# A change to a kernel

A Trainium2 kernel in raw Bass. Each change is traced through the code before it is run; then its result is given, and at the end why.

## The inputs

From the reference program:

~~~python
D_MODEL = 2048
BATCH = 1
SEQ = 256
DEPTH = 1
D_MIX = D_MODEL
D_RNN = D_MIX // 2
RNN_BLOCKS = 16
RNN_BLOCK = D_RNN // RNN_BLOCKS
CONV_WIDTH = 4
LRU_C = 8.0
MLA_HEADS = 8
QK_NOPE = 128
QK_ROPE = 64
V_HEAD = 128
D_ATT = MLA_HEADS * V_HEAD
Q_LORA = 512
KV_LORA = 512
ROPE_THETA = 10000.0
Q_BLOCK = 128
EPS = 1e-6
IN_SPLITS = (D_RNN, D_RNN, Q_LORA, KV_LORA, QK_ROPE, D_ATT)
D_IN = D_RNN + D_RNN + Q_LORA + KV_LORA + QK_ROPE + D_ATT
ADA_SCALE = 0.5
DEPTH_2 = 2
CHUNK = 64
N_A_LAYERS = DEPTH_2 // 2
N_B_LAYERS = DEPTH_2 - N_A_LAYERS
HEAD_DIM = 128
A_HEADS = D_MODEL // (2 * HEAD_DIM)
A_QK_WIDTH = A_HEADS * 2 * HEAD_DIM
A_V_WIDTH = A_HEADS * 2 * HEAD_DIM
B_HEADS = D_MODEL // HEAD_DIM
B_WIDTH = B_HEADS * HEAD_DIM
ROT_DIM = HEAD_DIM // 4
ROPE_THETA_2 = 500000.0
D_FF = 256 * ((8 * D_MODEL // 3 + 255) // 256)
CONV_WIDTH_2 = 3
_drawn_inputs = setup_inputs
def setup_inputs(seed=0):
    out = dict(first_inputs(seed))
    for name, value in second_inputs(seed + 1).items():
        if name != "x":
            out[name + "_2"] = value
    return out
def setup_inputs(seed=0):
    import zlib
    import numpy as np
    out = dict(_drawn_inputs(seed))
    spreads = {}
    factors = {'conv_b': 4.911,
     'b_rg_a': 25.26,
     'b_rg_x': 8.0,
     'q_a_norm': 8.0,
     'kv_a_norm': 8.0,
     'q_norm_nope': 8.0,
     'q_norm_rope': 8.0,
     'k_norm_nope': 8.0,
     'k_norm_rope': 8.0,
     'ffn_norm_g_2': 3.305,
     'a_q_norm_g_2': 3.837,
     'a_k_norm_g_2': 4.109,
     'a_lambda_k2_2': 44.482,
     'a_subln_g_2': 3.412,
     'kv_norm_g_2': 16.426,
     'ffn_conv_b_2': 8.0}
    for name, (base, spread) in spreads.items():
        noise = np.random.default_rng([zlib.crc32(name.encode()), seed]).standard_normal(out[name].shape)
        drawn = base * np.exp(spread * noise) if base else spread * noise
        out[name] = __import__('jax').numpy.asarray(drawn.astype(out[name].dtype))
    for name, factor in factors.items():
        out[name] = (out[name] * factor).astype(out[name].dtype)
    return out
~~~

## The kernel

This version passes the check below. Parts that the changes do not touch are left out, as marked.

~~~python
from contextlib import ExitStack, contextmanager
import numpy as np
import concourse.bass as bass
from concourse import mybir
F32 = mybir.dt.float32
F32R = mybir.dt.float32r
BF16 = mybir.dt.bfloat16
I32 = mybir.dt.int32
ALU = mybir.AluOpType
ACT = mybir.ActivationFunctionType
AX_X = mybir.AxisListType.X
LN_EXP = "natural_log_exp_and_others"
P = 128
TOK = 256
D = 2048
KT = D // P
# ... lines 17 to 26 left out
ROT = HD // 4
# ... lines 28 to 37 left out
TWO_PI = 2 * float(np.pi)
TWO_PI_PARTS = [6.28125, 253 * 2.0 ** -17, 85 * 2.0 ** -24]
TWO_PI_PARTS.append(TWO_PI - sum(TWO_PI_PARTS))
PI_BELOW, HALF_PI = 3.1415925, float(np.pi) / 2
ROUND = 1.5 * 2 ** 23
UK = 4
# ... lines 44 to 49 stand in the diff
U_PAIRS = [("nope", g) for g in range(4)] + [("rope", g) for g in range(2)] \
    + [("knope", g) for g in range(4)] + [("v", g) for g in range(4)]
N_U, N_GA = len(U_PAIRS), 16
QUARTER_AT = [4, 16, 28]
XR_AT = 40
U_AT = XR_AT + 4
# ... lines 56 to 114 left out
class Tally:
    def __init__(self, sem):
        self.sem, self.n, self.turn, self.per = sem, 0, None, 0
    def now(self):
        return self.n if self.turn is None else self.turn * self.per + self.n
    def next(self, k=1):
        self.n += k
        return self.sem, self.now()
    def one(self):
        self.n += 1
        return self.sem, 1
SEMAPHORES = [
    "const_in", "vec_in", "x_in", "pos_in", "rgw_in",
    "hi_ready", "unit_used", "acc_read",
    "sq_ready", "sums_ready", "sums_read", "rs_ready",
# ... lines 130 to 134 left out
class Tallies:
    def __init__(self, sems):
        (self.const_in, self.vec_in, self.x_in, self.pos_in, self.rgw_in,
         self.hi_ready, self.unit_used, self.acc_read,
         self.sq_ready, self.sums_ready, self.sums_read, self.rs_ready,
# ... lines 140 to 145 left out
         self.dve_step, self.act_step, self.store0, self.store1, *slots) = [Tally(s) for s in sems]
        self.raw_in, self.unit_split = slots[:RING], slots[RING:]
        self.all = [self.const_in, self.vec_in, self.x_in, self.pos_in, self.rgw_in,
                    self.hi_ready, self.unit_used, self.acc_read,
                    self.sq_ready, self.sums_ready, self.sums_read, self.rs_ready,
# ... lines 151 to 156 left out
                    self.gate_used, self.gate_summed, self.dve_step, self.act_step, self.store0, self.store1, *slots]
    @contextmanager
    def turns(self, eng, count, **per):
        names = SEMAPHORES + [f"{name}{s}" for name in ("raw_in", "unit_split") for s in range(RING)]
        with eng.Fori(0, count) as i:
            start = [t.n for t in self.all]
            for t, name in zip(self.all, names):
                t.turn, t.per = i, per.get(name, 0)
            yield i
            moved = {name: t.n - n for name, t, n in zip(names, self.all, start) if t.n != n}
            assert moved == {k: v for k, v in per.items() if v}, f"a turn moves {moved}"
            for t, n in zip(self.all, start):
                t.n, t.turn = n + t.per * count, None
def splits(units):
    return {f"unit_split{s}": units // RING for s in range(RING)}
# ... lines 172 to 178 stand in the diff
    def __init__(self, sems):
# ... lines 180 to 189 stand in the diff
UNIT = 64
FIRST_SLOT = 2
WEIGHTS_STEP, MOVING_STEP = 160, 64
UNITS = 32 + 96 + 32 + 2 * (2 * 88 + 2 * 48) + 96 + 32
def vector_loads(t):
    for name, rows in VEC_ROWS[1:]:
        at = VEC[name]
# ... lines 197 to 207 left out
        yield at // P, (at % P, rows, 0), src
    for first, src in ((VEC_CONV_W, t["ffn_conv_w_2"].rearrange("l j (f p) -> (l j f) p", p=P)),
                       (VEC_CONV_B, t["ffn_conv_b_2"].rearrange("l (f p) -> (l f) p", p=P))):
        done, rows = 0, src.shape[0]
        while done < rows:
            n = min(rows - done, P - (first + done) % P)
            yield (first + done) // P, ((first + done) % P, n, 0), src[done:done + n, :]
            done += n
def program(nc, t, out, consts):
    ctx = ExitStack()
    with ctx:
        sems = [ctx.enter_context(nc.semaphore(n)) for n in SEMAPHORES]
        sems += [ctx.enter_context(nc.semaphore(f"{name}{s}")) for name in ("raw_in", "unit_split") for s in range(RING)]
# ... lines 221 to 223 left out
        def sb(name, shape, dt=F32):
            return ctx.enter_context(nc.sbuf_tensor(name, [P, *shape], dt))
# ... lines 226 to 235 left out
        cst = sb("cst", [C_COLS * P + 2])
        ones = sb("ones", [P])
# ... lines 238 to 245 left out
        small = sb("small", [48])
        S = [sb(f"S{e}", [2, TOK]) for e in range(2)]
# ... lines 248 to 273 left out
        aring = nc.alloc_sbuf_tensor_at("aring", [P, ADA_RING, 1024], F32, offset=base)
        qx = nc.alloc_sbuf_tensor_at("qx", [P, LT, TOK], F32, offset=base)
        kvx = nc.alloc_sbuf_tensor_at("kvx", [P, LT, TOK], F32, offset=base + LT * TOK * 4)
        xc = nc.alloc_sbuf_tensor_at("xc", [P, 4, 2, TOK], F32, offset=base + 8 * TOK * 4)
        ri = nc.alloc_sbuf_tensor_at("ri", [P, 4, 2, 2 * TOK], F32, offset=base + 16 * TOK * 4)
        o = Overlay("pro_", tail)
# ... lines 280 to 286 stand in the diff
        pT1 = [o(f"pT{e}", [3 * P]) for e in range(2)]
        qn, kn = o("qn", [8, TOK]), o("kn", [8, TOK])
        v1 = o("v", [2, HEADS * V_DIM])
        qpe = o("qpe", [4, TOK])
        ssq = sb("ssq", [2, TOK])
# ... lines 292 to 311 left out
        sums = ctx.enter_context(nc.psum_tensor("sums", [P, 512], F32))
        scores = ctx.enter_context(nc.psum_tensor("scores", [P, 512], F32))
        turned = ctx.enter_context(nc.psum_tensor("turned", [P, 512], F32))
        mixed = ctx.enter_context(nc.psum_tensor("mixed", [P, 512], F32))
        def const(n, rows=P, cols=P):
            return cst[0:rows, n * P:n * P + cols]
        ident = const(C_IDENT)
        def bank(b):
# ... lines 320 to 329 left out
        def two(bank):
            return bank[:, :].rearrange("p (a b) -> p a b", a=2)
        block = ctx.enter_context(nc.Block())
        @block.sync
        def _(sp):
            T = Tallies(sems)
            F = FirstBlock(first_sems)
            unit = [FIRST_SLOT]
            def load(*pieces):
                s = unit[0] % RING
                if unit[0] < RING + FIRST_SLOT:
                    sp.wait_ge(T.gate_used.sem, GATE_LOADS - RING + s + 1)
                else:
                    sp.wait_ge(*T.unit_split[s].next())
                unit[0] += 1
                for to, src in pieces:
                    sp.dma_start(to(raw[:, s, :]), src).then_inc(T.raw_in[s].sem, UNIT // len(pieces))
            def tiles(w, row, cols, rows=UK):
                return w[row:row + rows * P, cols].rearrange("(k p) n -> p k n", p=P)
            def whole(slot):
                return slot.rearrange("p (k n) -> p k n", k=UK)
            def pair(w, cols, blocks=KT, row=0):
                for k in range(0, blocks, UK):
                    n = min(UK, blocks - k)
                    load((lambda slot, n=n: slot[:, 0:n * 256].rearrange("p (k n) -> p k n", k=n),
                          tiles(w, row + k * P, cols, n)))
            sp.dma_start(packs[0:KT, 0, :], t["c"].rearrange("l (f p) -> (l f) p", p=P)).then_inc(T.c_in.sem, 16)
            sp.dma_start(cst[:, :], consts).then_inc(T.const_in.sem, 16)
            sp.dma_start(xrow[:, :, :], t["x"][0].rearrange("(m p) d -> p m d", p=P)).then_inc(T.x_in.sem, 16)
            ada_loads, one_units, gate_loads = [0], [0], [0]
            w_ada, w_in = t["w_ada"][0], t["w_in"][0]
            def ada_load(part, r):
                n = ada_loads[0]
# ... lines 363 to 369 stand in the diff
            def one_load(*pieces):
                n = one_units[0]
                one_units[0] += 1
                if ONE_FREE[n]:
                    sp.wait_ge(F.w1_used.sem, ONE_FREE[n])
                for to, src in pieces:
                    sp.dma_start(to(n), src).then_inc(F.w1_in[n % ONE_RING].sem, UNIT // len(pieces))
            def lora_load(k):
                rows = w_in[k * P:(k + 1) * P, :]
                one_load((lambda n: lora_rows(n)[:, 0:LORA_COLS - ROPE], rows[:, QC:KR + ROPE]),
                         (lambda n: lora_rows(n)[:, LORA_COLS - ROPE:LORA_COLS], rows[:, KR:KR + ROPE]))
# ... lines 381 to 384 left out
            def gate_load():
                n = gate_loads[0]
                gate_loads[0] += 1
                if n >= RING:
                    sp.wait_ge(T.gate_used.sem, n - RING + 1)
                r, c = n % KT, 2 * D + (n // KT) * GATE_COLS
                sp.dma_start(raw[:, n % RING, :], w_ada[r * P:(r + 1) * P, c:c + GATE_COLS])\
# ... lines 392 to 401 left out
            sp.dma_start(positions[:, 0, :], t["positions"].to_broadcast([P, TOK])).then_inc(T.pos_in.sem, 16)
            sp.dma_start(positions[:, 1, :], t["positions_2"].to_broadcast([P, TOK])).then_inc(T.pos_in.sem, 16)
# ... lines 404 to 426 left out
            sp.wait_ge(F.rgw_zeroed.sem, 1)
# ... lines 428 to 484 left out
        def _(pool):
            F = FirstBlock(first_sems)
            for k0, kn in ADA_PARTS:
                pool.memset(ada[:, 2 * P * k0:2 * P * (k0 + kn)], 0.0).then_inc(F.zeroed.sem, 1)
            pool.wait_ge(F.turned_ready.sem, 1 + KT // 4 + 1)
            pool.memset(rgw[:, :, :, :], 0.0).then_inc(F.rgw_zeroed.sem, 1)
        @block.tensor
        def _(pe):
            T = Tallies(sems)
# ... lines 494 to 530 left out
            pe.transpose(turned[:, 0:KT], packs[0:KT, 0, :], cst[0:KT, 0:KT]).then_inc(F.turned_ready.sem, 1)
            pe.wait_ge(F.zeroed.sem, len(ADA_PARTS))
            for b in range(4):
                pe.matmul(bank(b), ident, ada[:, 2 * D - 512:2 * D], start=True, stop=False)
            pe.wait_ge(*T.x_in.next(16))
            pe.wait_ge(T.dve_step.sem, 1)
            for g in range(KT // 2 + 1):
                if g < KT // 2:
                    out, ready, read = ((turned, F.turned_ready, F.turned_read), (scores, F.scores_ready, F.scores_read))[g % 2]
                    if g != 1:
                        pe.wait_ge(*read.next())
                    for e in range(2):
                        for m in range(2):
                            at = 256 * e + P * m
                            mm = pe.transpose(out[:, at:at + P], xrow[:, m, (2 * g + e) * P:(2 * g + e + 1) * P], ident)
                    mm.then_inc(ready.sem, 1)
                if g:
                    pe.wait_ge(*F.sq_ready.next())
                    feature_sums(sq[(g - 1) % 2], ones[:, :], sums[:, 0:TOK], g == 1, g == KT // 2)\
                        .then_inc(F.sums_ready.sem, 1)
            def turn_packs(first, last):
                pe.wait_ge(*F.turned_read.next())
                for n, k in enumerate(range(first, last)):
                    r = PACK_ROWS[k]
                    mm = pe.transpose(turned[:, n * P:n * P + r], packs[0:r, k, :], cst[0:r, 0:r])
                mm.then_inc(F.turned_ready.sem, 1)
            pe.wait_ge(F.pack_in.sem, 16 * FIRST_PACK)
            turn_packs(0, 1)
            pe.wait_ge(*F.scores_read.next())
            one_units = [0]
            def one_unit():
                n = one_units[0]
                one_units[0] += 1
# ... lines 564 to 570 stand in the diff
                    pe.wait_ge(*T.cols_ready.next())
# ... lines 572 to 582 stand in the diff
                for c in range(2 * LT):
                    pe.matmul(bank(c // 2)[:, (c % 2) * TOK:(c % 2 + 1) * TOK], w[:, c * P:(c + 1) * P], xm[:, k, :],
                              start=False, stop=k == KT - 1 and c % 2 == 1)
                mm = pe.matmul(scores[:, 0:TOK], w[:, 2 * LORA:LORA_COLS], xm[:, k, :], start=k == 0, stop=k == KT - 1)
                mm.then_inc(F.w1_used.sem, 1)
            def two_tiles(out, right, k0, tokens_out=False, after=None):
                w = unit_tiles(one_unit())
                for j in range(2):
                    for k in range(UK):
                        x = right[:, k0 + k, :]
                        here = (x[:, j * P:(j + 1) * P], w[:, k, :]) if tokens_out else (w[:, k, j * P:(j + 1) * P], x)
                        mm = pe.matmul(out(j), *here, start=k == 0, stop=k == UK - 1)
                mm.then_inc(F.w1_used.sem, 1)
            def halves(b):
                return lambda j: b[:, j * TOK:(j + 1) * TOK]
            def quarter(q, columns=()):
                for i in range(8):
# ... lines 600 to 607 stand in the diff
                        pe.wait_ge(F.half_added.sem, n - 9)
# ... lines 609 to 629 stand in the diff
            for k in range(12, KT):
                lora(k)
            def lora_sums(what):
                if what == "q":
                    pe.wait_ge(F.mod_read.sem, len(ADA_PARTS))
                else:
# ... lines 636 to 638 left out
                m = const(C_ONES64) if what == "kr" else ones[:, :]
                for c in range(1 if what == "kr" else LT):
                    mm = pe.matmul(mixed[:, 0:TOK], m, squares[c // 2][:, c % 2, :], start=c == 0,
                                   stop=what == "kr" or c == LT - 1)
                mm.then_inc(F.sums_ready.sem, 1)
            def head_sums(n):
# ... lines 645 to 647 left out
                pe.wait_ge(*F.sums_read.next())
                m = const(C_ONES64) if U_PAIRS[n][0] == "rope" else ones[:, :]
                pe.matmul(sums[:, :], m, flat(sq[n % 2][:, :, :]), start=True, stop=True).then_inc(F.sums_ready.sem, 1)
            def rope_turn(src, heads, reads):
# ... lines 652 to 654 left out
                pe.matmul(mixed[:, 0:src.shape[1]], const(C_TURN), src, start=True, stop=True).then_inc(F.mixed_ready.sem, 1)
# ... lines 656 to 658 left out
            def take(*banks, read=None):
# ... lines 660 to 664 left out
                return bank(banks[0])
            def latent_scores(hd):
                pe.wait_ge(*F.scores_read.next())
                r = ROPE * (hd % 2)
                for m in range(2):
                    q, w = slice(m * P, m * P + P), P * (m + 1)
                    at = m * P
                    pe.matmul(scores[:, at:at + w], qn[:, hd, q], kn[:, hd, 0:w], start=True, stop=False)
# ... lines 673 to 702 left out
            def gate_sums(step):
                if step == 0:
                    pe.wait_ge(*F.sums_read.next())
# ... lines 706 to 711 left out
            pe.wait_ge(F.half_added.sem, 16)
# ... lines 713 to 768 left out
            def sums_bank():
                if "sums" in fresh:
                    pe.wait_ge(F.sums_read.sem, 13)
                else:
                    pe.wait_ge(*T.sums_read.next())
# ... lines 774 to 777 left out
            def stream_sums():
# ... lines 779 to 781 left out
                feature_sums(ssq, ones[:, :], sums[:, 0:TOK]).then_inc(T.sums_ready.sem, 1)
# ... lines 783 to 838 left out
            def diff_sums(n):
                pe.wait_ge(*T.sq_ready.next())
                sums_bank()
                pe.matmul(sums[:, :], ones[:, :], flat(sq[n][:, :, :]), start=True, stop=True).then_inc(T.sums_ready.sem, 1)
            def diff_out():
                pe.wait_ge(*T.mixed_read.next())
                pe.wait_ge(T.turned_read.sem, T.turned_read.now() + 1)
# ... lines 846 to 848 left out
            def diff_out_sums():
# ... lines 850 to 852 left out
                pe.matmul(sums[:, 0:TOK], ones[:, :], sq[0][:, 0, :], start=True, stop=True).then_inc(T.sums_ready.sem, 1)
# ... lines 854 to 879 left out
            with T.turns(pe, A_HEADS // 2 - 1, **splits(24), acc_read=6, heads_out=8, scores_read=4, sq_ready=6,
                         sums_read=6, mixed_read=2, weights_ready=2, turned_read=2, out_squares=2):
# ... lines 882 to 922 left out
            def stick_scores():
                pe.wait_ge(T.acc_read.sem, T.acc_read.now() + 1)
# ... lines 925 to 968 left out
        def _(act):
            T = Tallies(sems)
# ... lines 971 to 984 left out
            def split(to):
                act.wait_ge(*T.split_me.next())
                f(to[0], to[1], ACT.Copy).then_inc(T.hi_out.sem, 1)
            def root(width, n, to=None):
                act.wait_ge(*T.sums_ready.next())
                r = flat(rs[:, :, :])[:, 0:width] if to is None else to
                f(r, sums[:, 0:width], ACT.Ln, scale=1.0 / n, bias=epsc[:, 0:1]).then_inc(*T.sums_read.one())
                act.wait_ge(T.sums_read.sem, T.sums_read.now())
# ... lines 993 to 1001 left out
            f(small[:, 8:24], turned[:, 0:KT], ACT.Silu).then_inc(*F.turned_read.one())
# ... lines 1003 to 1009 left out
            for g in range(KT // 2):
                here, ready, read = ((turned, F.turned_ready, F.turned_read), (scores, F.scores_ready, F.scores_read))[g % 2]
# ... lines 1012 to 1014 left out
                f(flat(sq[g % 2][:, :, :]), here[:, :], ACT.Square).then_inc(F.sq_ready.sem, 1)
                f(flat(h[:, 2 * g:2 * g + 2, :]), here[:, :], ACT.Copy).then_inc(*read.one())
            def root_of(bank_sums, n, to, read, ready):
                f(to, bank_sums, ACT.Ln, scale=1.0 / n, bias=epsc[:, 0:1]).then_inc(*read.one())
                act.wait_ge(read.sem, read.now())
                f(to, to, ACT.Exp, scale=-0.5).then_inc(ready.sem, 1)
# ... lines 1021 to 1029 left out
            act.wait_ge(F.turned_read.sem, F.turned_read.now())
# ... lines 1031 to 1034 left out
            act.wait_ge(T.act_step.sem, T.act_step.now())
            f(sp8[:, 2, :], sp8[:, 2, :], ACT.Exp, scale=-1.0).then_inc(T.for_dve.sem, 1)
            columns(1, PACKS)
            for i in range(8):
                act.wait_ge(F.w1_used.sem, QUARTER_AT[0] + i + 1)
                f(flat(half[:, 2 * i:2 * i + 2, :]), (turned, sums)[i % 2][:, :], ACT.Copy).then_inc(F.half_out.sem, 1)
            act.wait_ge(F.mod_read.sem, 3)
            f(small[:, 2:4], small[:, 2:4], ACT.Exp).then_inc(T.for_dve.sem, 1)
# ... lines 1043 to 1053 left out
            f(tmp[0][:, 0, :], scores[:, 0:TOK], ACT.Square).then_inc(F.sq_ready.sem, 1)
# ... lines 1055 to 1073 left out
            for n, (what, g) in enumerate(U_PAIRS):
# ... lines 1075 to 1081 left out
                if what != "v":
                    f(flat(sq[n % 2][:, :, :]), bank(U_BANK[n]), ACT.Square).then_inc(F.sq_ready.sem, 1)
# ... lines 1084 to 1088 left out
            act.wait_ge(F.scores_read.sem, F.scores_read.now())
# ... lines 1090 to 1096 left out
            act.wait_ge(T.act_step.sem, T.act_step.now())
# ... lines 1098 to 1111 left out
            def latent_turned(hd):
                act.wait_ge(*F.turned_ready.next())
                f(pT1[hd % 2][:, :], turned[:, 0:3 * P], ACT.Copy).then_inc(*F.turned_read.one())
# ... lines 1115 to 1122 left out
            def rnn_gate(i):
                act.wait_ge(F.bank_read[GR_BANK[i]].sem, GR_READ[i])
                here = half[:, 8 + 2 * i:10 + 2 * i, :]
                f(here, here, ACT.Silu).then_inc(T.for_dve.sem, 1)
            for hd in range(8):
# ... lines 1128 to 1134 left out
                if hd % 2 == 0:
                    act.wait_ge(*T.for_act.next())
                    f(one_minus[it][:, :, :], one_minus[it][:, :, :], ACT.Ln, bias=tiny[:, 0:1]).then_inc(*T.act_step.one())
                    act.wait_ge(T.act_step.sem, T.act_step.now())
# ... lines 1139 to 1158 left out
            def turned_to(to, width=3 * P):
                act.wait_ge(*T.turned_ready.next())
                f(to, turned[:, 0:width], ACT.Copy).then_inc(*T.turned_read.one())
            def residual_product(units=8, squares=True, stored=False, ahead=0, table=True):
                def store(e, at, before):
                    act.wait_ge((T.store0, T.store1)[e].sem, before)
                    turned_to(flat(ob[e][:, :, :]), 2 * TOK)
                    act.wait_ge(T.turned_read.sem, T.turned_read.now())
# ... lines 1167 to 1207 left out
            def turn_copy(to, x, done):
                act.wait_ge(*T.heads_out.next(done))
                for a, b in ((0, ROT // 2), (ROT // 2, 0)):
                    act.dma_start(to[a:a + ROT // 2, :, :], x[b:b + ROT // 2, :, :]).then_inc(T.turn_in.sem, 16)
# ... lines 1212 to 1301 left out
            def stick_breaks(between=0):
                for e, (bank, ready) in enumerate(((scores, T.scores_ready), (turned, T.turned_ready))):
# ... lines 1304 to 1306 left out
                    for src, func, k in ((bank[:, 0:3 * P], ACT.Abs, {}), (LB[e][:, :], ACT.Exp, dict(scale=-1.0)),
                                         (LB[e][:, :], ACT.Ln, dict(bias=1.0))):
                        if func != ACT.Abs:
                            act.wait_ge(T.act_step.sem, T.act_step.now())
# ... lines 1311 to 1348 left out
        def _(dve):
            T = Tallies(sems)
            F = FirstBlock(first_sems)
            pairs = [0]
            tt, ts, stt = dve.tensor_tensor, dve.tensor_scalar, dve.scalar_tensor_tensor
            def step(op):
                op.then_inc(*T.dve_step.one())
            def own(tally=T.dve_step):
                dve.wait_ge(tally.sem, tally.now())
# ... lines 1358 to 1365 left out
            def evac(out_tiles, tiles=2, units=4, by=None, split=0):
# ... lines 1367 to 1370 left out
                dve.tensor_reduce(out_tiles, a[:, 0:tiles, :].rearrange("p t (b c) -> p t c b", b=2), axis=AX_X, op=ALU.add)\
                    .then_inc(*(T.dve_step if by else T.acc_read).one())
                own(T.dve_step if by else T.acc_read)
                if by == "rows":
                    tt(out_tiles, out_tiles, both(rx), ALU.mult).then_inc(*T.acc_read.one())
                if by == "partitions":
                    for m in range(2):
                        w = ts(out_tiles[:, m, :], out_tiles[:, m, :], rxT[:, m:m + 1], None, ALU.mult)
# ... lines 1379 to 1383 left out
            def tokens_roots():
                dve.wait_ge(*T.mixed_ready.next())
                dve.tensor_copy(rxT[:, :], mixed[:, 0:2]).then_inc(*T.mixed_read.one())
                own(T.mixed_read)
            def lo(to, src):
                dve.wait_ge(*T.hi_out.next())
                tt(to[:, :, TOK:2 * TOK], src, to[:, :, 0:TOK], ALU.subtract).then_inc(*T.lo_out.one())
# ... lines 1391 to 1405 left out
            for e, credit in enumerate((T.store0, T.store1)):
                dve.memset(small[:, 45 + e:46 + e], 0.0).then_inc(credit.sem, 16)
            dve.memset(xrp[:, :, 0:3], 0.0)
            step(dve.memset(ones[:, :], 1.0))
            dve.wait_ge(T.const_in.sem, 16)
# ... lines 1411 to 1436 stand in the diff
                here = [tile.rearrange("p (s k) -> p s k", s=2)[:, :, k0:k0 + kn]
                        for tile in (mod[:, 0:2 * KT], mixed[:, 0:2 * KT], b_ada)]
                dve.wait_ge(*F.mod_ready.next())
                if part == 2:
                    dve.tensor_copy(small[:, 2:4], mixed[:, 2 * KT:2 * KT + 2])
                tt(*here, ALU.add).then_inc(*F.mod_read.one())
                own(F.mod_read)
                scales = mod[:, KT + k0:KT + k0 + kn]
                step(ts(scales, scales, 1.0, None, ALU.add))
                own()
                for k in range(k0, k0 + kn):
                    ts(xm[:, k, :], xm[:, k, :], mod[:, KT + k:KT + k + 1], mod[:, k:k + 1], ALU.mult, ALU.add)\
                        .then_inc(*F.xm_ready.one())
            dve.wait_ge(F.turned_read.sem, 1)
            dve.wait_ge(F.zeroed.sem, len(ADA_PARTS))
# ... lines 1452 to 1471 stand in the diff
                tt(here, two((turned, sums)[i % 2]), here, ALU.add).then_inc(F.half_added.sem, 1)
            own()
            modulated(1)
            F.turned_read.n += 1
            own(F.turned_read)
            tt(small[:, 0:1], col("a_lambda_q1_2"), col("a_lambda_k1_2"), ALU.mult)
            tt(small[:, 1:2], col("a_lambda_q2_2"), col("a_lambda_k2_2"), ALU.mult).then_inc(*T.cols_ready.one())
            for k in range(2):
                ts(small[:, 40 + k:41 + k], col("a_subln_g_2", k), 1.0 - LAMBDA_INIT, None, ALU.mult)
            dve.wait_ge(T.pos_in.sem, 32)
            step(dve.tensor_copy(S[1][:, :, :], positions[:, :, :]))
            ada_rows(2, 0, 2)
            own()
            ang, turns_of = tmp[0], tmp[1]
            for e in range(2):
                w = ts(ang[:, e, :], S[1][:, e, :], cst[:, C_COLS * P + e:C_COLS * P + e + 1], None, ALU.mult)
            step(w)
            ada_rows(2, 2, 3)
            own()
            step(ts(turns_of[:, :, :], ang[:, :, :], 1.0 / TWO_PI, None, ALU.mult))
            ada_rows(2, 3, 4)
            own()
            step(ts(turns_of[:, :, :], turns_of[:, :, :], ROUND, ROUND, ALU.add, ALU.subtract))
            for n, part in enumerate(TWO_PI_PARTS):
                ada_rows(2, 4 + n, 5 + n)
                own()
                step(stt(ang[:, :, :], turns_of[:, :, :], -part, ang[:, :, :], ALU.mult, ALU.add))
            ada_rows(2, 8, 9)
            own()
            step(ts(ang[:, :, :], ang[:, :, :], PI_BELOW, -PI_BELOW, ALU.min, ALU.max))
            ada_rows(2, 9, 10)
            own()
            for e, (s, c) in enumerate(((sin1, cos1), (sinA, cosA))):
                dve.tensor_copy(s[:, :], ang[:, e, :])
                w = stt(c[:, :], ang[:, e, :], -1.0, ang[:, e, :], ALU.mult, ALU.max)
            step(w)
            ada_rows(2, 10, 11)
            own()
            for c in (cos1, cosA):
# ... lines 1511 to 1516 stand in the diff
            step(ts(p_, e_, 2.0, None, ALU.add))
            ada_rows(3, 0, 1)
            own()
# ... lines 1520 to 1526 stand in the diff
            step(tt(s2, s_, s_, ALU.mult))
            ada_rows(3, 3, 4)
            own()
            step(ts(p_, s2, 1.0 / 15, None, ALU.mult))
            ada_rows(3, 4, 5)
            own()
            for n in range(13, 1, -2):
                step(stt(p_, p_, 1.0 / n, s2, ALU.add, ALU.mult))
                ada_rows(3, 5 + (13 - n) // 2, 6 + (13 - n) // 2)
                own()
            step(stt(p_, p_, 1.0, s_, ALU.add, ALU.mult))
            step(ts(s2, vcol[:, VEC["lru_lambda"]:VEC["lru_lambda"] + 8], -1.0, 0.0, ALU.mult, ALU.max))
            ada_rows(3, 11, 12)
            own()
            step(stt(p_, p_, 2.0, s2, ALU.mult, ALU.add))
            ada_rows(3, 12, 13)
            own()
# ... lines 1544 to 1564 stand in the diff
                quarter_out(2, i)
                if i == 3:
                    modulated(5)
            modulated(6)
            def rotate(x, m, turned_x, cos, sin, ready, read):
                dve.wait_ge(*ready.next())
# ... lines 1571 to 1573 left out
                return tt(x, x, m, ALU.add)
            def lora_out(what):
                dve.wait_ge(F.rs_ready.sem, 2 if what == "q" else 3)
                for k in range(LT):
                    p = k // 2 + (0 if what == "q" else 2)
                    w = stt((qx if what == "q" else kvx)[:, k, :], bank(p)[:, (k % 2) * TOK:(k % 2 + 1) * TOK],
# ... lines 1580 to 1582 left out
            def rope_key():
                dve.wait_ge(F.rs_ready.sem, 4)
                stt(kpe[:, :], scores[:, 0:TOK], col("k_norm_rope"), rx[:, :], ALU.mult, ALU.mult)\
                    .then_inc(*F.heads_out.one())
                own(F.heads_out)
            def rnn_in(it):
# ... lines 1589 to 1591 left out
                out = (turned[:, :], sums[:, :], bank(0), bank(1))[it]
                read = (F.turned_read, F.sums_read, F.bank_read[0], F.bank_read[1])[it]
                if it == 1:
                    read.n = 1
                tt(xrp[:, :, 3:3 + TOK], out.rearrange("p (a b) -> p a b", a=2), half[:, 2 * it:2 * it + 2, :], ALU.add)\
                    .then_inc(*read.one())
                own(read)
            def conv(it):
                for j in range(4):
                    for e in range(2):
                        tap = col("conv_w", j * 8 + 2 * it + e)
                        if j == 0:
                            w = ts(xc[:, it, e, :], xrp[:, e, 0:TOK], tap, col("conv_b", 2 * it + e), ALU.mult, ALU.add)
                        else:
                            w = stt(xc[:, it, e, :], xrp[:, e, j:j + TOK], tap, xc[:, it, e, :], ALU.mult, ALU.add)
# ... lines 1607 to 1611 left out
            def head_out(n):
                what, g = U_PAIRS[n]
                dve.wait_ge(F.rs_ready.sem, 5 + n)
                to, gain = {"nope": (qn, "q_norm_nope"), "rope": (qpe, "q_norm_rope"), "knope": (kn, "k_norm_nope")}[what]
# ... lines 1616 to 1668 left out
            def latent_weights(hd):
# ... lines 1670 to 1673 left out
                for m in range(2):
                    part = p1[e][:, m * P:m * P + (m + 1) * P]
# ... lines 1676 to 1698 left out
            def att_out(g):
                dve.wait_ge(F.bank_read[GA_BANK[g]].sem, GA_READ[g])
                dve.wait_ge(*F.mixed_ready.next())
                tt(tmp[0][:, :, :], two(mixed), S[0][:, :, :], ALU.mult).then_inc(*F.mixed_read.one())
            def att_lo(it):
                lo(ys[:, 8 + 2 * it:10 + 2 * it, :], tmp[0][:, :, :])
            def rnn_gate(i):
                dve.wait_ge(F.w1_used.sem, GR_AT + i + 1)
                here = half[:, 8 + 2 * i:10 + 2 * i, :]
                tt(here, two(bank(GR_BANK[i])), here, ALU.add).then_inc(F.bank_read[GR_BANK[i]].sem, 1)
# ... lines 1709 to 1744 left out
            tt(mod[:, 2 * KT:3 * KT], sums[:, 0:KT], vcol[:, VEC["b_ada"] + 2 * KT:VEC["b_ada"] + 3 * KT], ALU.add)\
                .then_inc(F.sums_read.sem, 1)
# ... lines 1747 to 1787 left out
            def head_norm(to, src, gain):
                dve.wait_ge(*T.rs_ready.next())
                stt(to[:, :, :], src[:, :, :], col(gain), rs[:, :, :], ALU.mult, ALU.mult).then_inc(*T.heads_out.one())
                own(T.heads_out)
            def head_turn(x, turned_x):
                here, m = x[0:ROT, :, :], tmp[1][0:ROT, :, :]
# ... lines 1794 to 1797 left out
                tt(here, here, m, ALU.add).then_inc(*T.heads_out.one())
            def diff_weights():
# ... lines 1800 to 1803 left out
                for m in range(2):
                    part = slice(m * P, m * P + (m + 1) * P)
# ... lines 1806 to 1808 left out
                for m in range(2):
                    part = slice(m * P, m * P + (m + 1) * P)
                    w = stt(wA[:, part], pA[:, 1, part], small[:, 38 + m:39 + m], wA[:, part], ALU.mult, ALU.add)
                w.then_inc(*T.weights_ready.one())
            def diff_out(turn=None):
                dve.wait_ge(*T.mixed_ready.next())
                dve.tensor_copy(oA[:, :, :], two(mixed)).then_inc(*T.mixed_read.one())
                own(T.mixed_read)
                dve.tensor_copy(small[:, 47:48], oA[:, 0, 0:1]).then_inc(*T.for_act.one())
# ... lines 1818 to 1820 left out
                tt(sq[0][:, 0, :], sq[0][:, 0, :], sq[0][:, 1, :], ALU.add).then_inc(*T.out_squares.one())
# ... lines 1822 to 1947 left out
            def stick_logs(e):
                dve.wait_ge(*T.mixed_ready.next())
                tt(AB[e][:, :], AB[e][:, :], mixed[:, 0:3 * P], ALU.subtract).then_inc(*T.mixed_read.one())
                own(T.mixed_read)
                dve.tensor_copy(small[:, 47:48], AB[e][:, 0:1]).then_inc(*T.for_act.one())
            def stick_out():
                dve.wait_ge(*T.mixed_ready.next())
                dve.tensor_copy(tmp[0][:, :, :], two(mixed)).then_inc(*T.mixed_read.one())
                own(T.mixed_read)
                dve.tensor_copy(small[:, 47:48], tmp[0][:, 0, 0:1]).then_inc(*T.split_me.one())
# ... lines 1958 to 2017 left out
~~~

## The check

Each version is built for the chip and then run in the instruction-level simulator with its race detector on. The run must end, and the outputs must be finite and agree with the reference within bounds. A version can fail by a data race, a semaphore race, a deadlock, NaN or inf, wrong values, a read of memory that it has not written, or a refusal by the build. The simulator fills memory that was never written with NaN and refuses most reads of bytes that still belong to an earlier tile.

## Change 1, to the kernel above

~~~diff
--- before.py
+++ after.py
@@ -44,6 +44,7 @@
 RING = 4
 ADA_PARTS = [(0, 2), (2, 2), (4, 2), (6, 2), (8, 4), (12, 2), (14, 2)]
 ADA_RING = 8
+ADA_SHARED = {0: 12, 1: 11}
 GATE_COLS = 1024
 GATE_LOADS = KT * D // GATE_COLS
 LORA_COLS = 2 * LORA + 2 * ROPE
@@ -172,7 +173,8 @@
 FIRST_SEMAPHORES = (
     ["zeroed", "ada_used", "mod_ready", "mod_read", "xm_ready", "half_out", "half_added", "lora_read", "w1_used",
      "one_turned_ready", "one_turned_read", "one_sums_ready", "one_sums_read", "one_sq_ready", "one_rs_ready",
-     "one_scores_ready", "one_scores_read", "one_mixed_ready", "one_mixed_read", "one_heads_out", "rgw_zeroed", "pack_in"]
+     "one_scores_ready", "one_scores_read", "one_mixed_ready", "one_mixed_read", "one_heads_out", "rgw_zeroed", "pack_in",
+     "ada_product"]
     + [f"ada_in{s}" for s in range(ADA_RING)] + [f"w1_in{s}" for s in range(ONE_RING)]
     + [f"bank_read{b}" for b in range(4)] + [f"gate_in{s}" for s in range(RING)])
 class FirstBlock:
@@ -180,10 +182,15 @@
         (self.zeroed, self.ada_used, self.mod_ready, self.mod_read, self.xm_ready, self.half_out, self.half_added, self.lora_read, self.w1_used,
          self.turned_ready, self.turned_read, self.sums_ready, self.sums_read, self.sq_ready, self.rs_ready,
          self.scores_ready, self.scores_read, self.mixed_ready, self.mixed_read, self.heads_out, self.rgw_zeroed,
-         self.pack_in, *slots) = [Tally(s) for s in sems]
+         self.pack_in, self.ada_product, *slots) = [Tally(s) for s in sems]
         self.ada_in, slots = slots[:ADA_RING], slots[ADA_RING:]
         self.w1_in, slots = slots[:ONE_RING], slots[ONE_RING:]
         self.bank_read, self.gate_in = slots[:4], slots[4:]
+def ada_on_tensor(n):
+    return n % KT >= ADA_SHARED.get(n // KT, KT)
+def ada_taken(n):
+    mine = ada_on_tensor(n)
+    return sum(1 for m in range(n + 1) if ada_on_tensor(m) == mine)
 N_VECTORS = len(VEC_ROWS) - 1 + 2 + 3 + 1
 FIRST_PACK = 6
 RES_STAGES = 6
@@ -280,7 +287,6 @@
         xrow = o("xrow", [2, D])
         ada = o("ada", [2 * D])
         packs = o("packs", [PACKS, P])
-        ada_odd = o("ada_odd", [2, 512])
         o = Overlay("one_", tail)
         rgw = o("rgw", [2, 8, P])
         p1 = [o(f"p{e}", [3 * P]) for e in range(2)]
@@ -363,7 +369,8 @@
                 ada_loads[0] += 1
                 k0, kn = ADA_PARTS[part]
                 if n >= ADA_RING:
-                    sp.wait_ge(F.ada_used.sem, n - ADA_RING + 1)
+                    m = n - ADA_RING
+                    sp.wait_ge((F.ada_product if ada_on_tensor(m) else F.ada_used).sem, ada_taken(m))
                 sp.dma_start(aring[:, n % ADA_RING, 0:2 * kn * P].rearrange("p (s c) -> p s c", s=2),
                              w_ada[r * P:(r + 1) * P, 0:2 * D].rearrange("p (s c) -> p s c", s=2)[:, :, k0 * P:(k0 + kn) * P])\
                   .then_inc(F.ada_in[n % ADA_RING].sem, 16)
@@ -564,7 +571,7 @@
                 pe.wait_ge(*F.w1_in[n % ONE_RING].next(UNIT))
                 return n
             def mod_columns(part):
-                pe.wait_ge(F.ada_used.sem, KT * (part + 1))
+                pe.wait_ge(F.ada_used.sem, ada_taken(KT * part + ADA_SHARED.get(part, KT) - 1))
                 pe.wait_ge(F.mod_read.sem, part)
                 k0, kn = ADA_PARTS[part]
                 if part == 2:
@@ -572,11 +579,24 @@
                     pe.matmul(mixed[:, 2 * KT:2 * KT + 2], ones[:, :], small[:, 0:2], start=True, stop=True)
                 for n in range(2 * kn):
                     c, at = KT * (n // kn) + k0 + n % kn, (2 * k0 + n) * P
-                    mm = pe.matmul(mixed[:, c:c + 1], ada[:, at:at + P], ones[:, 0:1], start=True, stop=part >= 2)
-                    if part < 2:
-                        mm = pe.matmul(mixed[:, c:c + 1], ada_odd[:, part, n * P:n * P + P], ones[:, 0:1],
-                                       start=False, stop=True)
+                    mm = pe.matmul(mixed[:, c:c + 1], ada[:, at:at + P], ones[:, 0:1], start=part not in ADA_SHARED,
+                                   stop=part not in ADA_SHARED or n == 2 * kn - 1)
                 mm.then_inc(F.mod_ready.sem, 1)
+            def ada_products(part):
+                k0, kn = ADA_PARTS[part]
+                pe.wait_ge(F.mod_read.sem, part)
+                pe.matmul(mixed[:, k0:KT + k0 + kn], ident, ada[:, 2 * D - KT - kn:2 * D], start=True, stop=False)
+                for r in range(ADA_SHARED[part], KT):
+                    n = KT * part + r
+                    pe.wait_ge(F.ada_in[n % ADA_RING].sem, 16 * (n // ADA_RING + 1))
+                    for m in range(2 * kn):
+                        c = KT * (m // kn) + k0 + m % kn
+                        mm = pe.matmul(mixed[:, c:c + 1], aring[:, n % ADA_RING, m * P:m * P + P], small[:, 8 + r:9 + r],
+                                       start=False, stop=False)
+                    mm.then_inc(F.ada_product.sem, 1)
+            def keep_busy(bank):
+                for _ in range(2):
+                    pe.matmul(bank[:, 0:TOK], ident, cst[:, 0:TOK], start=True, stop=True)
             def lora(k):
                 w = lora_rows(one_unit())
                 pe.wait_ge(F.xm_ready.sem, k + 1)
@@ -600,8 +620,6 @@
                     n = 8 * q + i
                     if n == 0:
                         pe.wait_ge(*F.turned_read.next())
-                    if n == 1:
-                        pe.wait_ge(*F.sums_read.next())
                     if 2 <= n <= 9:
                         pe.wait_ge(F.half_out.sem, n - 1)
                     if n > 9:
@@ -609,21 +627,30 @@
                     two_tiles(halves((turned, sums)[i % 2]), xm, q * UK)
                     if i in columns:
                         mod_columns(columns[i])
+            ada_products(0)
             mod_columns(0)
+            keep_busy(turned)
             lora(0)
             lora(1)
             pe.wait_ge(T.vec_in.sem, 16 * (N_VECTORS - FIRST_PACK))
             turn_packs(1, PACKS)
+            ada_products(1)
             mod_columns(1)
+            pe.wait_ge(*F.sums_read.next())
+            keep_busy(sums)
             lora(2)
             lora(3)
-            quarter(0, {6: 2})
+            quarter(0, {5: 2})
             lora(4)
             lora(5)
             mod_columns(3)
+            pe.wait_ge(F.half_out.sem, 8)
+            keep_busy(sums)
             lora(6)
             lora(7)
             quarter(1, {7: 4})
+            pe.wait_ge(F.half_added.sem, 7)
+            keep_busy(turned)
             for k in range(8, 12):
                 lora(k)
             quarter(2, {3: 5, 7: 6})
@@ -1411,26 +1438,16 @@
             dve.tensor_copy(identb[:, :], ident)
             dve.tensor_copy(causalb[:, :], const(C_CAUSAL))
             dve.tensor_copy(chunkb[:, :], const(C_CHUNK))
-            ada_loads = [0]
             def ada_rows(part, r0, r1):
                 k0, kn = ADA_PARTS[part]
                 here = ada[:, 2 * P * k0:2 * P * (k0 + kn)]
                 for r in range(r0, r1):
-                    n = ada_loads[0]
-                    ada_loads[0] += 1
-                    row, c = aring[:, n % ADA_RING, 0:2 * kn * P], small[:, 8 + r:9 + r]
-                    odd = part < 2 and r % 2 == 1
-                    to = ada_odd[:, part, :] if odd else here
+                    n = KT * part + r
                     dve.wait_ge(F.ada_in[n % ADA_RING].sem, 16 * (n // ADA_RING + 1))
-                    if part < 2 and r >= 2:
-                        dve.wait_ge(F.ada_used.sem, F.ada_used.now() - 1)
-                    if part >= 2 and r:
+                    if r:
                         own(F.ada_used)
-                    if odd and r == 1:
-                        w = ts(to, row, c, None, ALU.mult)
-                    else:
-                        w = stt(to, row, c, to, ALU.mult, ALU.add)
-                    w.then_inc(*F.ada_used.one())
+                    stt(here, aring[:, n % ADA_RING, 0:2 * kn * P], small[:, 8 + r:9 + r], here, ALU.mult, ALU.add)\
+                        .then_inc(*F.ada_used.one())
             def modulated(part):
                 k0, kn = ADA_PARTS[part]
                 b_ada = vcol[:, VEC["b_ada"]:VEC["b_ada"] + 2 * KT]
@@ -1452,20 +1469,17 @@
             def normed_tiles(g):
                 two_tiles = slice(2 * g, 2 * g + 2)
                 step(tt(xm[:, two_tiles, :], h[:, two_tiles, :], rs[:, 0, :].unsqueeze(1).to_broadcast([P, 2, TOK]), ALU.mult))
-            ada_rows(0, 0, 12)
+            ada_rows(0, 0, ADA_SHARED[0])
             dve.wait_ge(F.rs_ready.sem, 1)
-            normed_tiles(0)
-            ada_rows(0, 12, KT)
-            normed_tiles(1)
-            normed_tiles(2)
+            for g in range(4):
+                normed_tiles(g)
             F.turned_read.n = 1 + KT // 4 + 1
             own(F.turned_read)
             own()
             modulated(0)
-            for g in range(3, KT // 2):
-                ada_rows(1, 3 * g - 9, 3 * g - 6)
+            ada_rows(1, 0, ADA_SHARED[1])
+            for g in range(4, KT // 2):
                 normed_tiles(g)
-            ada_rows(1, 15, KT)
             def quarter_out(q, i):
                 dve.wait_ge(F.w1_used.sem, QUARTER_AT[q] + i + 1)
                 here = half[:, 2 * i:2 * i + 2, :]
@@ -1511,6 +1525,7 @@
                 w = ts(c[:, :], c[:, :], -1.0, HALF_PI, ALU.mult, ALU.add)
             w.then_inc(*T.angle_ready.one())
             ada_rows(2, 11, KT)
+            modulated(2)
             dve.wait_ge(*T.for_dve.next())
             e_, s_, s2, p_ = sp8[:, 2, :], tmp[0][:, 0, 0:8], tmp[0][:, 0, 8:16], tmp[0][:, 0, 16:24]
             own(T.angle_ready)
@@ -1520,7 +1535,6 @@
             step(dve.reciprocal(p_, p_))
             ada_rows(3, 1, 2)
             own()
-            modulated(2)
             step(tt(s_, e_, p_, ALU.mult))
             ada_rows(3, 2, 3)
             own()
@@ -1544,21 +1558,20 @@
             ts(sp8[:, 0, :], p_, LRU_C, None, ALU.mult)
             step(ts(sp8[:, 1, :], p_, -LRU_C, None, ALU.mult))
             ada_rows(3, 13, KT)
-            ada_rows(4, 0, 1)
             modulated(3)
             dve.wait_ge(*T.for_dve.next())
             step(tt(small[:, 4:5], small[:, 3:4], small[:, 2:3], ALU.subtract))
-            ada_rows(4, 1, 2)
+            ada_rows(4, 0, 2)
             own()
             step(ts(small[:, 4:5], small[:, 4:5], -LAMBDA_INIT, None, ALU.add))
             done = 2
-            for i, rows in enumerate((5, 7, 8, 10, 11, 13, 14, 16)):
+            for i, rows in enumerate((5, 7, 8, 10, 11, 13, 15, 16)):
                 ada_rows(4, done, rows)
                 done = rows
                 quarter_out(1, i)
             modulated(4)
             done = 0
-            for i, rows in enumerate((14, 16, 18, 20, 22, 25, 28, 32)):
+            for i, rows in enumerate((14, 17, 20, 23, 26, 29, 32, 32)):
                 for r in range(done, rows):
                     ada_rows(5 + r // KT, r % KT, r % KT + 1)
                 done = rows
~~~

### Trace

1. Hunks in order.
 - `ADA_SHARED = {0: 12, 1: 11}`: parts 0 and 1 give rows 12..15 and 11..15 to the tensor engine.
 - New semaphore `ada_product`, added to the name list and to the unpacking.
 - `ada_on_tensor`, `ada_taken`: row ownership and per-owner counts.
 - `ada_odd` (1024 fp32) leaves overlay `pro_`.
 - `ada_load`: the slot-free wait picks one of two semaphores.
 - `mod_columns`: new wait count, start/stop flags; the `ada_odd` matmuls go.
 - `ada_products(part)`: accumulates into bank `mixed` from `aring` and `small[:, 8+r]`.
 - `keep_busy(bank)`: dummy matmuls into `turned` or `sums`.
 - `quarter`: the wait on `sums_read` at n == 1 goes; the tensor sequence gains calls.
 - Vector engine: `ada_rows` rewritten, tiles and `modulated` calls reordered.

2. Names. `pack_in` was last before `*slots` in both lists, and `ada_product` follows it in both. The slot groups keep their order. Closed.

3. Counts. `ada_taken(n)` counts rows 0..n of the same owner. Part 0: vector rows 0..11 give 12. `mod_columns(0)` waits `ada_taken(11)` = 12. Part 1: n = 16+11-1 = 26, vector rows 12+11 = 23. Part 2: `ADA_SHARED.get(2, 16)` gives n = 47, so 23+16 = 39. The vector engine increments `ada_used` once per own row: 12, 23, 39. They agree. Part 6: n = 111, 103. Only the vector engine increments it, in order.

4. Ring. Load n = 20 waits for m = 12, tensor owned, count 1 on `ada_product`; n = 23 waits m = 15, count 4; n = 24 waits m = 16, `ada_used` 13; n = 35 waits m = 27, `ada_product` 5; n = 39 waits m = 31, count 9. `mm.then_inc` sits on the last matmul of a row, and the Trainium skill's TensorE page says matmuls complete in program order, so the slot is free. Can one `ada_in` semaphore be met by different DMAs? Load n+8 issues only after row n's consumer waited for 16*(n//8+1). Closed.

5. Is `small[:, 8+r]` visible to the tensor engine? It is written by `f(small[:, 8:24], turned[:, 0:KT], ACT.Silu).then_inc(*F.turned_read.one())`, increment 1. The tensor engine consumes `turned_read` by `next()` at even g from g = 0, and once more in `turn_packs(0, 1)`, before `ada_products`. The first wait is for 1. Closed.

6. Accumulation in `mixed`. Opening matmul: `mixed[:, k0:KT+k0+kn]`, with moving operand `ada[:, 2*D-KT-kn:2*D]`. Part 0: columns 0..17, width 18, source 4078..4095. Part 1: columns 2..19, width 18. Widths match. The source must be zero: it is the tail of part 6 (k0 = 14, kn = 2, range 3584..4095), which `pool.memset` clears and the vector engine first touches at `ada_rows(6...)`, in quarter 2's loop. The tensor engine passed `F.zeroed` >= 7 earlier. Is the later write ordered after the read? Load 96 follows m = 88, much later than `ada_product` 9, through rows 32..39. Closed.

7. Does the range destroy live data? Part 1's opening writes columns 2..19, including 16 and 17, part 0's scale columns. `pe.wait_ge(F.mod_read.sem, part)` waits for 1, the vector engine's read of part 0. Columns 2, 3, 18, 19 accumulate for part 1. Start clears the bank's written bits, and zero is written in the 18 columns, so later adds land on zero.
 In part 0, `mod_columns(0)` adds `ada` sums to columns 0, 1, 16, 17 with start False; n = 3 is last with stop. In part 1, n//2 gives 18, 19. Columns match `KT*(m//kn)+k0+m%kn`. Other engines touch `mixed` meanwhile? `mod_read` 0 is no wait for part 0; no earlier printed use of `mixed` exists, though lines 494 to 530 are left out. Part 2 uses start=True per column with columns 32, 33; disjoint columns, unchanged form.

8. Products: stationary `aring[:, slot, m*P:m*P+P]`, moving `small[:, 8+r:9+r]`. Output column c gets, per output partition, the sum over input partitions of weight × c: exactly the scaled row summed over partitions, as `ada` against `ones` gives. fp32 everywhere. Closed. Slot data: two pieces s of kn*P, index m*P up to 4*128 = 512, inside 1024.

9. Vector rows: `if r: own(F.ada_used)`; `own` uses `now()`, the count after its own increments. Row 0 writes a region that only the pool cleared, under the `zeroed` wait. `ada_rows(0,...)` first accumulates on zero; correct. `ada_rows(2,...)` row n = 32+r; consistent. `aring` row of shared parts never read by the vector engine.

10. `normed_tiles` order. `dve.wait_ge(F.rs_ready.sem, 1)`, then g 0..3, then `own()` and `modulated(0)` on k = 0, 1. Before, tiles 0..2 preceded it. `modulated(0)` needs `mod_ready` 1, which needs `ada_used` 12 and `ada_product` rows 12..15: no dependence on later vector work. Tensor order before it: `F.scores_read`, `sums_ready` work, scalar-engine driven apart from the early waits for loads, `zeroed` and `dve_step` 1. Load 12..15 wait m = 4..7, vector rows. No cycle. Tiles 4..7 finish before `modulated(1)` on k = 2, 3 (g = 1, done) and before `own()` there. `xm` tiles 8..15 are waited via `own()` before later use.

11. Tensor waits. After `mod_columns(0)`, `keep_busy(turned)` writes `turned[:, 0:TOK]`. Last writer was `turn_packs(0, 1)`; is the scalar read of `turned` done? `turn_packs(1, PACKS)` waits `F.turned_read.next()` only afterwards. So between `turn_packs(0,1)`, which increments `turned_ready`, and `keep_busy(turned)`, does any wait cover the scalar or vector copy of the packed columns? The vector side performs `F.turned_read.n = 1 + KT//4 + 1` = 6 and `own(F.turned_read)` before `modulated(0)`, after `mod_columns(0)`; `mod_columns(0)` waits only for `ada_used` 12 and `mod_read` 0. The `ada_used` increments come from rows 0..11, before that own.

12. Could the read be covered otherwise? `F.scores_read.next()` after `turn_packs(0, 1)` covers the last scores reading (g = 7). The scalar engine reads g = 7's scores in its loop, before the packed columns (`columns(1, PACKS)` comes later; the first is in left-out 1021 to 1029, ending `act.wait_ge(F.turned_read.sem, ...)`). The transposes of pack 0 follow the wait on `turned_read` for g = 6. Turned reads: Silu 1, g = 0, 2, 4, 6 make 5, pack 0 makes 6. The tensor engine's `next()` calls: g = 0, 2, 4, 6 take 1..4, `turn_packs(0,1)` takes 5, `turn_packs(1, PACKS)` takes 6. So the wait for 6 comes after `keep_busy(turned)`.

13. Does `lora(0)` or anything before supply it? `lora(0)` waits `xm_ready` 1, implying `modulated(0)` and `turned_read` 6, but it follows `keep_busy(turned)` too. `ada_products(0)` waits `ada_in` for rows 12..15, whose loads wait `ada_used` 5..8. These rows do not need the pack read. So the dummy matmuls may overwrite pack 0's transposed columns, or collide with a read of the bank. In other calls: `keep_busy(sums)` after `sums_read.next()`, after `half_out` 8, and `keep_busy(turned)` after `half_added` 7 (half index 14 of turned is n = 14, seventh of quarter 1) have waits.

14. The unguarded access depends on time for its bytes, yet nothing orders it: the tensor write against the scalar read of `turned`. A detector that follows semaphores reports it on any schedule. The remaining hunks show no cycle: `quarter` {5: 2} waits `ada_used` 39, while `modulated(2)` moves before `dve.wait_ge(*T.for_dve.next())`, and the `sums_read` wait was moved earlier, not lost.

15. Forecast. The leading suspicion is `keep_busy(turned)` after `mod_columns(0)`, which lacks the wait for `turned_read` 6 on the printed lines. The exact reader in lines 1021 to 1029 is left out, but the count 1 + KT//4 + 1 places it. A data race is expected first.

Verdict before the run: it fails with a data race (chance of passing: 14 in 100).

### Result

The version failed with a data race.

~~~text
PsumBankConflict: PSUM bank conflict (core 0): PE WRITE(turned) and the earlier Activation READ(turned) both use PSUM bank 6, partitions 0-31, and nothing orders them: the earlier instruction is Activation instruction #26 and engine PE is only synchronized with Activation instructions through #23.
Prior Instruction I-8647 : ACT Activation wait:S[one_turned_ready]>=6 out=[dt.float32@vcol_set:[[640, 128], [1, 128]]] in=[dt.float32@turned_set:[[512, 128], [1, 128]], 0, 1, 0] func=ActivationFunctionType.Copy  update:S[one_turned_read]++1
Current Instruction I-1987 :  PE Matmult out=[dt.float32@turned_set:[[512, 128], [1, 256]]] in=[dt.float32@cst_set:[[1026, 128], [1, 256]], dt.float32@cst_set:[[1026, 128], [1, 128]]] start_tensor_calc=True stop_tensor_calc=True tile_size=(128, 128) tile_position=(0, 0) 
~~~

## Trying a fix

Step 13 found this fault. The PE write is the first `keep_busy(turned)`; Activation #26, waiting for `one_turned_ready` >= 6, reads pack 0 in bank 6 and makes the sixth `one_turned_read` increment. PE is synchronized only through #23, so a wait for 6 before the call would order the two.

~~~diff
--- before.py
+++ after.py
@@ -630,4 +630,5 @@
             ada_products(0)
             mod_columns(0)
+            pe.wait_ge(F.turned_read.sem, 1 + KT // 4 + 1)
             keep_busy(turned)
             lora(0)
~~~

The wait for 6 orders the dummy write after the pack read, whose `turned_ready` the tensor engine has already given, so no new cycle is seen. It leaves the tally alone, and `turn_packs(1, PACKS)` still takes 6. The other three `keep_busy` calls have covering waits. The remaining risk is a hidden fault in the left-out load order against the earlier `modulated(2)`, or in the `mixed` accumulation. Chance of passing: 80 in 100.

The patched version passed the check.

The pass confirms that the wait for 6 orders the dummy write after the pack read and that the hidden faults the forecast feared do not show; the patched version was not run on a chip. It cures the fault and keeps every part of the change. The wait adds no new dependency to `lora(0)`, since its `xm_ready` wait already stands behind `turned_read` 6. For the same reason the call could stand after `lora(0)` without the added wait; that version was not run.

## Why change 1 failed

The Trainium skill's PSUM page gives the rule: a TensorE write and a ScalarE read of one bank and quadrant must be ordered. Before the change the tensor engine next wrote `turned` inside `turn_packs(1, PACKS)`, behind its own wait.

A chip would be exposed (not run): by that page an overlap raises PSUM_COLLISION and spoils reads, and an early matmul would replace the pack columns outright.

The trace in hindsight. Two clauses of the trace are too wide. Step 11 puts the vector engine's `own(F.turned_read)` after `mod_columns(0)`; it stands before the wait for `mod_ready` in `modulated(0)`, so nothing orders it after. Step 9's last sentence holds only for the rows given to the tensor engine: `ada_rows` still reads rows 0..11 of part 0 and 0..10 of part 1. Steps 11 to 13 decided the forecast, and their counts hold. Step 12 placed the reader by counts because its lines are left out; the message settles that it is an Activation copy. Step 7's claim about earlier uses of `mixed` rests on printed lines only. The two `keep_busy(sums)` calls and the later `keep_busy(turned)` stand unchanged in the patched version, which agrees with step 13's waits.

To carry over. When a TensorE write is added into a PSUM bank, find the earlier accesses of that bank by other engines and check that the write is ordered after each. A wait for the access's own count does this, and so does a wait for something that is itself ordered after the access; a wait for the count before it does not.
